# A change to a kernel

A Trainium2 kernel in raw Bass. Each change is traced through the code before it is run; then its result is given, and at the end why.

## The inputs

From the reference program:

~~~python
D_MODEL = 1024
BATCH = 1
SEQ = 1024
DEPTH = 2
CHUNK = 64
EPS = 1e-6
NEG = -1e30
TINY = 1e-30
N_BRANCH = 3
BR_WIDTH = D_MODEL // 2
A_HEADS = 4
A_DK = BR_WIDTH // A_HEADS
A_DV = BR_WIDTH // A_HEADS
B_HEADS = 8
B_KV_HEADS = 2
B_HD = BR_WIDTH // B_HEADS
B_GROUP = B_HEADS // B_KV_HEADS
B_ROT = B_HD // 4
ROPE_THETA = 500000.0
WINDOW = 128
WIN_PREV_CHUNKS = WINDOW // CHUNK - 1
C_HEADS = 4
C_DK = BR_WIDTH // C_HEADS
C_DV = BR_WIDTH // C_HEADS
CONV_W = 4
SPLIT_SIZES = (
    A_HEADS * A_DK, A_HEADS * A_DK, A_HEADS * A_DV, BR_WIDTH,
    B_HEADS * B_HD, B_KV_HEADS * B_HD, B_KV_HEADS * B_HD, BR_WIDTH,
    2 * C_HEADS * C_DK, C_HEADS * C_DV, 2 * C_HEADS, C_HEADS * C_DV, BR_WIDTH,
)
N_IN = sum(SPLIT_SIZES)
kernel_name = "hybrid_hgrn2_swa_mlstm_gated"
_drawn_inputs = setup_inputs
def setup_inputs(seed: int = 0) -> dict:
    key = jax.random.key(seed)
    ks = jax.random.split(key, 16)
    f32 = jnp.float32
    nrm = lambda k, shp, sc: jax.random.normal(k, shp, f32) * sc
    f_bias = jnp.broadcast_to(jnp.linspace(3.0, 6.0, C_HEADS, dtype=f32), (DEPTH, C_HEADS))
    mlstm_gate_b = jnp.concatenate([nrm(ks[8], (DEPTH, C_HEADS), 0.1),
                                    f_bias + nrm(ks[9], (DEPTH, C_HEADS), 0.1)], axis=-1)
    return {
        "x": nrm(ks[0], (BATCH, SEQ, D_MODEL), 1.0),
        "norm_g": 1.0 + nrm(ks[1], (DEPTH, D_MODEL), 0.02),
        "w_in": nrm(ks[2], (DEPTH, D_MODEL, N_IN), D_MODEL ** -0.5),
        "conv_w": nrm(ks[3], (DEPTH, CONV_W, 2 * C_HEADS * C_DK), CONV_W ** -0.5),
        "conv_b": nrm(ks[4], (DEPTH, 2 * C_HEADS * C_DK), 0.01),
        "hgrn_lb": nrm(ks[5], (DEPTH, A_HEADS * A_DK), 0.5),
        "hgrn_norm_g": 1.0 + nrm(ks[6], (DEPTH, A_DV), 0.02),
        "attn_sinks": nrm(ks[7], (DEPTH, B_HEADS), 0.5),
        "mlstm_gate_b": mlstm_gate_b,
        "mlstm_norm_g": 1.0 + nrm(ks[10], (DEPTH, C_HEADS * C_DV), 0.02),
        "w_mg": nrm(ks[11], (DEPTH, D_MODEL, N_BRANCH * D_MODEL), D_MODEL ** -0.5),
        "b_mg": nrm(ks[12], (DEPTH, N_BRANCH * D_MODEL), 0.01),
        "w_br": nrm(ks[13], (DEPTH, N_BRANCH, BR_WIDTH, D_MODEL), BR_WIDTH ** -0.5),
        "w_out": nrm(ks[14], (DEPTH, D_MODEL, D_MODEL), D_MODEL ** -0.5),
        "final_g": 1.0 + nrm(ks[15], (D_MODEL,), 0.02),
    }
def setup_inputs(seed=0):
    import zlib
    import numpy as np
    out = dict(_drawn_inputs(seed))
    spreads = {}
    factors = {'norm_g': 3.284,
     'conv_b': 32.382,
     'hgrn_lb': 3.288,
     'hgrn_norm_g': 6.184,
     'attn_sinks': 64.0,
     'mlstm_norm_g': 8.0,
     'b_mg': 8.0,
     'final_g': 8.196}
    for name, (base, spread) in spreads.items():
        noise = np.random.default_rng([zlib.crc32(name.encode()), seed]).standard_normal(out[name].shape)
        drawn = base * np.exp(spread * noise) if base else spread * noise
        out[name] = __import__('jax').numpy.asarray(drawn.astype(out[name].dtype))
    for name, factor in factors.items():
        out[name] = (out[name] * factor).astype(out[name].dtype)
    return out
~~~

## The kernel

This version passes the check below. Parts that the changes do not touch are left out, as marked.

~~~python
from contextlib import ExitStack
import numpy as np
import concourse.bass as bass
from concourse import mybir
F32 = mybir.dt.float32
F32R = mybir.dt.float32r
I32 = mybir.dt.int32
ALU = mybir.AluOpType
ACT = mybir.ActivationFunctionType
AX = mybir.AxisListType.X
P = 128
DEPTH = 2
D = 1024
T = 1024
KB = D // P
NT = T // P
HALF = 512
HEADS = 4
BR = 512
CHUNK = 64
EPS = 1e-6
# ... lines 22 to 27 left out
AQ, AF, AI, AZ, BQ, BK, BV, BZ = 0, 512, 1024, 1536, 2048, 2560, 2688, 2816
CQ, CK, CV, CIF, CO, CZ = 3328, 3840, 4352, 4864, 4872, 5384
RING = 3
BEHIND = (2, 2, 3)
C_ID, C_ONE, C_ROT, C_NEG, C_LVL = 0, 128, 256, 384, 512
C_COS = C_LVL + 64 * LEVELS
C_SIN = C_COS + T
C_END = C_SIN + T
R_CW, R_CB, R_LB, R_CG, R_AG, R_NG, R_FG, R_END = 0, 64, 80, 88, 96, 98, 114, 122
# ... lines 37 to 42 left out
        self.sem, self.first, self.per, self.by = sem, first, per, by
        self.layer = sum(per.get(p, 0) * n for p, n in PHASES.items())
    def at(self, here, k):
        phase, layer, index = here
        before = 0
        for p, n in PHASES.items():
            if p == phase:
                break
            before += self.per.get(p, 0) * n
        assert self.first + before + k > 0, "a wait against a register's value stays positive"
        value = layer * (self.layer * self.by) + (self.first + before + k) * self.by
        if self.per.get(phase, 0) and not (isinstance(index, int) and index == 0):
            value = value + index * (self.per[phase] * self.by)
        return self.sem, value
def constants():
# ... lines 58 to 77 left out
    cos, sin = np.ones((P, T), np.float32), np.zeros((P, T), np.float32)
# ... lines 79 to 89 left out
def tiles(ap):
    return ap.rearrange("p (t c) -> p t c", c=P)
def build(nc, x, norm_g, w_in, conv_w, conv_b, hgrn_lb, hgrn_norm_g, attn_sinks, mlstm_gate_b,
          mlstm_norm_g, w_mg, b_mg, w_br, w_out, final_g, consts, dups, out):
    ctx = ExitStack()
    with ctx:
# ... lines 96 to 102 left out
        whi = [place(f"w_hi{s}", D, F32R) for s in range(RING)]
        wlo = [place(f"w_lo{s}", D, F32R) for s in range(RING)]
        hhi = place("h_hi", KB * T, F32R).rearrange("p (k t) -> p k t", k=KB)
        hlo = place("h_lo", KB * T, F32R).rearrange("p (k t) -> p k t", k=KB)
        slots_at = base[0]
        slots = place("slots", 23 * T).rearrange("p (s t) -> p s t", t=T)
        uhi = place("u_hi", 4 * T, F32R, slots_at + 4 * T * 4).rearrange("p (k t) -> p k t", k=4)
        ulo = place("u_lo", 4 * T, F32R, slots_at + 8 * T * 4).rearrange("p (k t) -> p k t", k=4)
        cst = place("constant_table", C_END)
        prm = place("parameter_columns", R_END)
        bmg = place("b_mg_columns", DEPTH * 24)
        hp = place("head_parameters", 16)
        ng = place("norm_g_columns", KB)
        sinks_all = place("sinks_everywhere", 16)
        sinks = place("sink_columns", 8)
# ... lines 118 to 121 left out
        small = place("small", 16 * 5)
        gb = place("gate_bias", 2)
        assert base[0] <= nc.sbuf_usable_end, base[0] - nc.sbuf_usable_end
        ident = cst[:, C_ID:C_ID + P]
        ones = cst[:, C_ONE:C_ONE + P]
        rotm = cst[:, C_ROT:C_ROT + P]
        negm = cst[:, C_NEG:C_NEG + P]
        cos, sin = cst[:, C_COS:C_COS + T], cst[:, C_SIN:C_SIN + T]
        def S(n):
            return slots[:, n, :]
        aq, ak, avt, cq, ck, cvt, bq, z0, z1, z2 = (S(n) for n in range(10))
        ast, cst_v = avt, cvt
        W = [S(10 + n) for n in range(9)]
        kd = [S(19), S(20)]
        vtok, vsh = S(21), S(22)
        xs = slots[:, 0:8, :]
        us = slots[:, 0:4, :]
        mg = slots[:, 12:20, :]
        ga = [S(20), S(21)]
        gt = S(22)
        psum = ctx.enter_context(nc.psum_tensor("psum", [P, 8 * HALF], F32))
        dense = [psum[:, 0:T], psum[:, T:2 * T]]
        mb = [psum[:, 2 * T + n * HALF:2 * T + (n + 1) * HALF] for n in range(4)]
        m01, m23 = psum[:, 2 * T:3 * T], psum[:, 3 * T:4 * T]
# ... lines 146 to 149 left out
        def event(name, first=0, by=1, **per):
            return Event(ctx.enter_context(nc.semaphore(name)), first, per, by)
        landed = [event(f"w_landed{s}", by=16, pro=1, head=(4, 4, 3)[s], merge=1, out=(1, 1, 0)[s]) for s in range(RING)]
# ... lines 153 to 173 stand in the diff
        k_cos = event("k_duplicate_read", pro=4)
        kd_done = event("keys_ready", pro=2)
        v_copied = event("v_copied", pro=1)
        v_t = event("v_transposed", pro=1)
        v_tok = event("v_by_token", pro=1)
        v_sh = event("v_shifted", first=1, by=16, pro=2)
# ... lines 180 to 188 left out
        r_in = event("rows_reloaded", by=16, pro=3)
# ... lines 190 to 273 left out
        br_taken = event("branch_taken", first=1, merge=2)
        m_hi = event("merged_hi", join=KB)
        m_lo = event("merged_lo", join=KB)
        xo_in = [event("x_old_landed0", by=16, out=1), event("x_old_landed1", by=16, out=1)]
        x_dst = event("x_stored", by=16, pro=1)
# ... lines 279 to 286 stand in the diff
            own[name] = event(name + "_step", **per)
# ... lines 288 to 293 stand in the diff
            for ev in events:
                eng.sem_inc(ev.sem, ev.first * ev.by)
        def plain(eng):
            eng.sem_inc(passed, 1)
        def layers(eng, pro, head, mid, branch, merge, join, outs, calm=False):
            with eng.Fori(0, DEPTH, 1) as layer:
                pro(("pro", layer, 0), layer)
                if calm:
                    plain(eng)
                with eng.Fori(0, 2, 1) as g:
                    with eng.Fori(0, 2, 1) as j:
                        i = g * 2 + j
                        head(("head", layer, i), layer, i, g)
                mid(("mid", layer, 0), layer)
                if calm:
                    plain(eng)
                with eng.Fori(0, 3, 1) as b:
                    branch(("branch", layer, b), ("merge", layer, b * 4), b)
                    if calm:
                        plain(eng)
                    with eng.Fori(0, 4, 1) as d:
                        merge(("merge", layer, b * 4 + d), layer, b, d)
                join(("join", layer, 0), layer)
                if calm:
# ... lines 318 to 323 stand in the diff
        def _(sp):
            def load(here, j, src):
                sp.wait_ge(*split.at(here, j - BEHIND[min(j, 2)] + 1))
                s = j % RING
# ... lines 328 to 335 stand in the diff
                    load(here, j, cols(w_in, layer, i * P + c0))
            def merge(here, layer, b, d):
                for j in range(2):
                    load(here, j, cols(w_mg, layer, b * D + d * 256 + j * P))
                src = w_br[bass.ds(layer, 1), bass.ds(b, 1), :, bass.ds(d * 256, 256)]
                load(here, 2, src.rearrange("l b (k p) n -> p (l b k) n", p=P))
            def outs(here, layer, e):
# ... lines 343 to 348 stand in the diff
            step = own["pool"]
            def halve(here, j):
                s = j % RING
                pool.wait_ge(*landed[s].at(here, j // RING + 1))
                pool.wait_ge(*block_done.at(here, j - BEHIND[min(j, 2)] + 1))
                plain(pool)
                pool.tensor_copy(whi[s], raw[s]).then_inc(step.sem, 1)
                pool.wait_ge(*step.at(here, j + 1))
                pool.tensor_tensor(wlo[s], raw[s], whi[s].bitcast(F32), ALU.subtract).then_inc(split.sem, 1)
            def body(n):
                def run(here, *rest):
# ... lines 360 to 366 stand in the diff
                for n in range(n0, n1):
                    ins = pe.transpose(dst[:, (n - n0) * P:(n - n0 + 1) * P], src[:, n * P:(n + 1) * P], ident)
                return ins
            def project(here, j, kk, hi, lo, dst, w0=0, step=P):
                s = j % RING
                for half in range(2):
                    t = slice(half * HALF, (half + 1) * HALF)
                    n = 0
                    for k in range(kk):
                        w = slice(k * step + w0, k * step + w0 + P)
                        for ww, xx in ((whi[s], hi), (wlo[s], hi), (whi[s], lo)):
# ... lines 378 to 427 stand in the diff
            def head(here, layer, i, g):
                def dense_block(j):
                    wait_block(here, j, j % 2, j // 2)
                    project(here, j, KB, hhi, hlo, dense[j % 2]).then_inc(block_done.sem, 1)
# ... lines 432 to 525 left out
                transposes(ck, m01).then_inc(c_kt.sem, 1)
# ... lines 527 to 557 left out
            def merge(here, layer, b, d):
                for j in range(2):
                    wait_block(here, j, j, 0)
                    project(here, j, KB, hhi, hlo, dense[j]).then_inc(block_done.sem, 1)
                pe.wait_ge(*split.at(here, 3))
                pe.wait_ge(*u_lo.at(("branch", layer, b), 4))
# ... lines 564 to 582 stand in the diff
                    ins = pe.transpose(dense[n % 2][:, k * P:(k + 1) * P], xs[:, k, n * P:(n + 1) * P], ident)
                ins.then_inc(fin_t.sem, 1)
        @block.scalar
        def _(act):
            step = own["act"]
            LNEXP = "natural_log_exp_and_others"
# ... lines 589 to 595 stand in the diff
                (rows[R_CG:R_CG + 8, 0:P], mlstm_norm_g.rearrange("l (j c) -> (l j) c", c=P)),
                (rows[R_AG:R_AG + 2, 0:P], hgrn_norm_g),
                (rows[R_NG:R_NG + 16, 0:P], norm_g.rearrange("l (j c) -> (l j) c", c=P)),
                (rows[R_FG:R_FG + 8, 0:P], final_g.rearrange("(j c) -> j c", c=P)),
                (rows[0:DEPTH * 24, P:2 * P], b_mg.rearrange("l (j c) -> (l j) c", c=P)),
                (sinks_all, attn_sinks.rearrange("(o l) h -> o (l h)", o=1).partition_broadcast(P)),
# ... lines 602 to 617 stand in the diff
                    n[0] += 1
                    act.wait_ge(*step.at(here, n[0]))
# ... lines 620 to 629 stand in the diff
                mine()
# ... lines 631 to 651 stand in the diff
                act.activation(W[5][0:4, :], W[4][0:4, :], ACT.Abs).then_inc(step.sem, 1)
                mine()
# ... lines 654 to 659 stand in the diff
                mine()
                act.activation(W[5][0:4, :], W[5][0:4, :], ACT.Exp).then_inc(r_exp.sem, 1)
                act.wait_ge(*r_exp.at(here, 1))
                act.wait_ge(*r_dec.at(here, 1))
# ... lines 664 to 669 stand in the diff
                    act.dma_start(z0[0:32, (kind - 3) * P:(kind - 2) * P],
                                  row_d[kind].rearrange("h (t c) -> (h t) c", c=P)).then_inc(r_in.sem, 16)
                act.dma_start(dec, dec_d.partition_broadcast(P)).then_inc(r_in.sem, 16)
            def head(here, layer, i, g):
# ... lines 674 to 677 left out
                def empty(j, ev, dst, func, **kw):
                    act.wait_ge(*block_done.at(here, j + 1))
                    act.activation(dst, dense[j % 2], func, **kw).then_inc(ev.sem, 1)
                def emptied_by(ev, j):
                    act.wait_ge(*ev.at(here, 1))
                    act.sem_inc(emptied[j % 2].sem, 1)
# ... lines 684 to 691 left out
                for q in range(4):
                    act.wait_ge(*b_d.at(here, q + 1))
                    p = W[q // 2][:, (q % 2) * HALF:(q % 2 + 1) * HALF]
                    act.activation(p, p, ACT.Exp).then_inc(b_e.sem, 1)
                    act.activation(small[:, 32 + 4 * q:36 + 4 * q], small[:, 16 + 4 * q:20 + 4 * q], ACT.Exp).then_inc(step.sem, 1)
# ... lines 697 to 699 left out
                for q in range(4):
                    act.wait_ge(*b_pt.at(here, q + 1))
                    act.activation(W[2 + q // 2][:, (q % 2) * HALF:(q % 2 + 1) * HALF], mb[q], ACT.Copy).then_inc(b_ptc.sem, 1)
# ... lines 703 to 706 left out
                act.dma_start(u_d[1, bass.ds(i, 1)].rearrange("o p t -> p (o t)"), W[8]).then_inc(b_st.sem, 16)
                act.wait_ge(*a_f.at(here, 1))
                act.activation(W[0], W[0], ACT.Ln).then_inc(a_ln.sem, 1)
# ... lines 710 to 753 left out
                act.activation(W[5], m23, ACT.Copy).then_inc(c_vtok.sem, 1)
                act.wait_ge(*c_dx.at(here, 1))
                act.activation(W[0], W[0], ACT.Exp).then_inc(c_dm.sem, 1)
                act.wait_ge(*a_done.at(here, 1))
                act.dma_start(u_d[0, bass.ds(i, 1)].rearrange("o p t -> p (o t)"), W[8]).then_inc(a_stored.sem, 16)
# ... lines 759 to 762 left out
                act.activation(W[3], m01, ACT.Abs).then_inc(c_ab.sem, 1)
                act.wait_ge(*c_mx.at(here, 1))
                act.activation(W[3], W[3], ACT.Ln).then_inc(step.sem, 1)
                mine()
                act.activation(W[3], W[3], ACT.Exp, scale=-1.0).then_inc(c_r.sem, 1)
                act.wait_ge(*c_h.at(here, 1))
                act.activation(W[4], W[8], ACT.Square).then_inc(c_sq.sem, 1)
                act.wait_ge(*c_ss.at(here, 1))
                act.activation(W[3], m01, ACT.Ln, bias=EPS, scale=1.0 / P).then_inc(step.sem, 1)
                mine()
                act.activation(W[3], W[3], ACT.Exp, scale=-0.5).then_inc(c_rs.sem, 1)
                act.wait_ge(*c_done.at(here, 1))
                act.dma_start(u_d[2, bass.ds(i, 1)].rearrange("o p t -> p (o t)"), W[8]).then_inc(c_stored.sem, 16)
                assert n[0] == OWN["act"]["head"], n
            def branch(here, merging, b):
# ... lines 778 to 780 left out
                act.wait_ge(*block_done.at(merging, 0))
                act.wait_ge(*u_lo.at(here, 0))
                act.dma_start(us, u_d[bass.ds(b, 1)].rearrange("b k p t -> p (b k) t")).then_inc(u_in.sem, 16)
                act.wait_ge(*u_in.at(here, 1))
                for k in range(4):
                    act.activation(uhi[:, k, :], us[:, k, :], ACT.Copy).then_inc(u_hi.sem, 1)
            def merge(here, layer, b, d):
                for j in range(2):
                    act.wait_ge(*block_done.at(here, j + 1))
                    act.wait_ge(*br_taken.at(here, 0))
                    act.activation(ga[j], dense[j], ACT.Sigmoid, bias=bmg[:, bass.ds(layer * 24 + b * 8 + d * 2 + j, 1)]).then_inc(g_sig.sem, 1)
# ... lines 792 to 824 stand in the diff
        @block.vector
        def _(dve):
# ... lines 827 to 835 left out
                assert n[0] == OWN["dve"][phase], (phase, n)
            def told(here, ins, ev, k):
# ... lines 838 to 902 stand in the diff
                f, lf, cum, m, a, ig, wend = W[4][0:4, :], W[6][0:4, :], W[1][0:4, :], W[7][0:4, :], W[8][0:4, :], W[3][0:4, :], W[5][0:4, :]
                link(dve.tensor_scalar(lf, f, 0.0, None, ALU.min))
                dve.wait_ge(*r_abs.at(here, 1))
                link(dve.tensor_tensor(lf, lf, wend, ALU.subtract))
# ... lines 907 to 911 left out
                link(dve.tensor_tensor(ig, ig, cum, ALU.subtract))
                link(dve.tensor_tensor(tiles(wend), tiles(ig), tiles(a)[:, :, P - 1:P].to_broadcast([4, NT, P]), ALU.add))
                link(dve.tensor_copy(lf[:, 0:P], a[:, 0:P]))
                told(here, dve.tensor_tensor(tiles(lf)[:, 1:NT, :], tiles(a)[:, 1:NT, :],
# ... lines 916 to 928 stand in the diff
                for w in range(4):
                    plain(dve)
                    link(dve.tensor_copy(hp[:, 2 * w:2 * w + 2], prm[:, bass.ds(layer * 32 + i + w * 8, 5)][:, 0:5:4]))
# ... lines 932 to 942 left out
                dve.wait_ge(*v_sh.at(("head", layer, 0), 0))
# ... lines 944 to 1033 left out
                def taps(j, ev, dst, col, out_ev):
                    dve.wait_ge(*ev.at(here, 1))
                    src = dense[j % 2]
# ... lines 1037 to 1142 left out
            def mid(here, layer):
                dve.wait_ge(*c_stored.at(here, 0))
                dve.memset(slots[:, 12:20, :], 0.0).then_inc(cleared.sem, 1)
                dve.wait_ge(*cleared.at(("branch", layer, 0), 0))
            def branch(here, merging, b):
                for k in range(4):
                    dve.wait_ge(*u_hi.at(here, k + 1))
                    dve.tensor_tensor(ulo[:, k, :], us[:, k, :], uhi[:, k, :].bitcast(F32), ALU.subtract).then_inc(u_lo.sem, 1)
            def merge(here, layer, b, d):
                n, link = counted(here)
                for j in range(2):
# ... lines 1154 to 1156 left out
                    else:
                        dve.wait_ge(*block_done.at(here, 3))
                    link(dve.tensor_tensor(gt, ga[j], (m01, m23)[j], ALU.mult))
                    dst = slots[:, bass.ds(d * 2 + (12 + j), 1), :].rearrange("p o t -> p (o t)")
                    told(here, dve.tensor_tensor(dst, dst, gt, ALU.add), br_taken, j + 1)
                tally("merge", n)
            def join(here, layer):
# ... lines 1164 to 1169 stand in the diff
                    dve.wait_ge(*xo_in[j].at(here, 1))
# ... lines 1171 to 1188 stand in the diff
    import concourse.bacc as bacc
    from concourse.bass_utils import run_bass_kernel_spmd
    nc = bacc.Bacc("TRN2", target_bir_lowering=False, num_devices=1)
# ... lines 1192 to 1197 left out
~~~

## The check

Each version is built for the chip and then run in the instruction-level simulator with its race detector on. The run must end, and the outputs must be finite and agree with the reference within bounds. A version can fail by a data race, a semaphore race, a deadlock, NaN or inf, wrong values, a read of memory that it has not written, or a refusal by the build. The simulator fills memory that was never written with NaN and refuses most reads of bytes that still belong to an earlier tile.

## Change 1, to the kernel above

~~~diff
--- before.py
+++ after.py
@@ -153,21 +153,24 @@
         split = event("w_split", first=2, pro=3, head=11, merge=3, out=2)
         block_done = event("block_done", first=2, pro=3, head=11, merge=3, out=2)
         emptied = [event("dense0_emptied", first=1, pro=2, head=6, merge=1, out=1),
-                   event("dense1_emptied", first=1, pro=1, head=5, merge=1, out=1)]
+                   event("dense1_emptied", first=1, pro=2, head=5, merge=1, out=1)]
+        ident_in = event("identity_landed", by=16)
         setup_in = event("setup_landed", by=16)
+        table_in = event("tables_landed", by=16)
         setup_t = event("setup_transposed")
         setup_c = event("setup_copied")
-        x_in = [event("x_landed0", by=16), event("x_landed1", by=16)]
+        x_in = [event(f"x_landed{n}", by=16) for n in range(4)]
         x_t = event("x_transposed")
         x_c = event("x_copied")
         x_ready = event("x_ready", first=1, out=2)
-        sq = event("squared", pro=8)
-        sq_sum = event("squares_summed", pro=8)
+        sq = event("squared", first=NT, out=2)
+        sum_cleared = event("sum_cleared", join=1)
+        sq_sum = event("squares_summed", first=NT, out=2)
         ssq = event("sum_broadcast", pro=1)
         rstd = event("rstd_ready", pro=1)
         hn = event("h_normalised", pro=8)
         h_hi = event("h_hi_ready", pro=8)
-        h_lo = event("h_lo_ready", pro=8)
+        h_lo = [event("h_lo_even_ready", pro=4), event("h_lo_odd_ready", pro=4)]
         dup_in = event("dups_landed", by=16, pro=1)
         k_copied = event("k_copied", pro=1)
         k_rot = event("k_duplicated", pro=4)
@@ -279,8 +282,8 @@
         fin = event("final_step")
         fin_t = event("final_transposed")
         fin_c = event("final_copied")
-        fin_a = event("final_log")
-        y_out = [event("y_stored0", by=16), event("y_stored1", by=16)]
+        fin_g = event("final_g_landed", by=16)
+        y_out = [event(f"y_stored{n}", by=16) for n in range(4)]
         passed = ctx.enter_context(nc.semaphore("waits_passed"))
         own = {}
         for name, per in OWN.items():
@@ -288,6 +291,8 @@
         block = ctx.enter_context(nc.Block())
         def once(ev, k):
             return ev.sem, (ev.first + k) * ev.by
+        def early(ev, k):
+            return ev.sem, k * ev.by
         def last(ev, k=0):
             return ev.sem, (ev.first + DEPTH * ev.layer + k) * ev.by
         def begin(eng, *events):
@@ -318,6 +323,8 @@
                     plain(eng)
                 with eng.Fori(0, 4, 1) as e:
                     outs(("out", layer, e), layer, e)
+        def wait_lo(eng, here, k):
+            eng.wait_ge(*h_lo[k % 2].at(here, k // 2 + 1))
         def nothing(*_):
             pass
         @block.sync
@@ -328,8 +335,12 @@
                 sp.dma_start(raw[s].rearrange("p (k n) -> p k n", k=src.shape[1]), src).then_inc(landed[s].sem, 16)
             def cols(w, layer, c0, n=P):
                 return w[bass.ds(layer, 1), :, bass.ds(c0, n)].rearrange("l (k p) n -> p (l k) n", p=P)
+            for n in range(NT):
+                if n >= 4:
+                    sp.wait_ge(*once(x_t, n - 3))
+                sp.dma_start(W[1 + n % 4], x[0, n * P:(n + 1) * P, :]).then_inc(x_in[n % 4].sem, 16)
             def pro(here, layer):
-                for j, c0 in enumerate((BK, BV, CIF)):
+                for j, c0 in enumerate((CIF, BK, BV)):
                     load(here, j, cols(w_in, layer, c0))
             def head(here, layer, i, g):
                 for j, c0 in enumerate((BQ, BZ, AQ, AF, AI, CQ, CK, CV, AZ, CO, CZ)):
@@ -343,6 +354,13 @@
                 for j in range(2):
                     load(here, j, cols(w_out, layer, e * 256 + j * P))
             layers(sp, pro, head, nothing, nothing, merge, nothing, outs)
+            sp.wait_ge(*m_lo.at(("join", DEPTH - 1, 0), KB))
+            sp.dma_start(mg[:, 0, :], final_g.rearrange("(o c) -> o c", o=1).partition_broadcast(P)).then_inc(fin_g.sem, 16)
+            for n in range(NT):
+                sp.wait_ge(*once(fin_c, n + 1))
+                sp.dma_start(out[0, n * P:(n + 1) * P, :], W[4 + n % 4]).then_inc(y_out[n % 4].sem, 16)
+            for n in range(4):
+                sp.wait_ge(*once(y_out[n], 2))
         @block.gpsimd
         def _(pool):
             begin(pool, split)
@@ -360,7 +378,15 @@
                     for j in range(n):
                         halve(here, j)
                 return run
-            layers(pool, body(3), body(11), nothing, nothing, body(3), nothing, body(2))
+            def pro(here, layer):
+                halve(here, 0)
+                halve(here, 1)
+                for k in range(1, KB, 2):
+                    pool.wait_ge(*h_hi.at(here, k + 1))
+                    plain(pool)
+                    pool.tensor_tensor(hlo[:, k, :], W[4 + k % 4], hhi[:, k, :].bitcast(F32), ALU.subtract).then_inc(h_lo[1].sem, 1)
+                halve(here, 2)
+            layers(pool, pro, body(11), nothing, nothing, body(3), nothing, body(2))
         @block.tensor
         def _(pe):
             def transposes(src, dst, n0=0, n1=NT):
@@ -378,50 +404,66 @@
                             ins = pe.matmul(dst[:, t], ww[:, w], xx[:, k, t], start=(n == 0), stop=(n == 3 * kk - 1))
                             n += 1
                 return ins
+            def project_landing(j, dst, ready):
+                s = j % RING
+                for k in range(KB):
+                    ready(k)
+                    w = slice(k * P, (k + 1) * P)
+                    for half in range(2):
+                        t = slice(half * HALF, (half + 1) * HALF)
+                        for n, (ww, xx) in enumerate(((whi[s], hhi), (wlo[s], hhi), (whi[s], hlo))):
+                            ins = pe.matmul(dst[:, t], ww[:, w], xx[:, k, t], start=(k == 0 and n == 0), stop=(k == KB - 1 and n == 2))
+                return ins
             def wait_block(here, j, d, k):
                 pe.wait_ge(*split.at(here, j + 1))
                 pe.wait_ge(*emptied[d].at(here, k))
             begin(pe, block_done)
-            pe.wait_ge(*once(setup_in, 12))
-            pe.transpose(m01[:, 0:R_END], W[8][0:R_END, 0:P], ident[0:R_END, 0:R_END])
-            pe.transpose(m01[:, 128:128 + DEPTH * 24], W[8][0:DEPTH * 24, P:2 * P], ident[0:DEPTH * 24, 0:DEPTH * 24]).then_inc(setup_t.sem, 1)
+            pe.wait_ge(*once(ident_in, 1))
             for n in range(NT):
-                pe.wait_ge(*once(x_in[n % 2], n // 2 + 1))
+                pe.wait_ge(*once(x_in[n % 4], n // 4 + 1))
                 if n >= 2:
                     pe.wait_ge(*once(x_c, n - 1))
+                    pe.wait_ge(*early(sq, n - 1))
                 dst = dense[n % 2]
-                src = W[n % 2]
+                src = W[1 + n % 4]
                 for k in range(KB):
                     ins = pe.transpose(dst[:, k * P:(k + 1) * P], src[:, k * P:(k + 1) * P], ident)
                 ins.then_inc(x_t.sem, 1)
+                if n == 3:
+                    pe.wait_ge(*once(setup_in, 11))
+                    pe.transpose(m01[:, 0:R_END], W[8][0:R_END, 0:P], ident[0:R_END, 0:R_END])
+                    pe.transpose(m01[:, 128:128 + DEPTH * 24], W[8][0:DEPTH * 24, P:2 * P], ident[0:DEPTH * 24, 0:DEPTH * 24]).then_inc(setup_t.sem, 1)
             pe.wait_ge(*once(x_c, NT))
+            pe.wait_ge(*once(setup_c, 2))
             def pro(here, layer):
-                pe.wait_ge(*sq_sum.at(here, 8))
+                def duplicate(g, r):
+                    dst = (m01, m23)[r]
+                    for half in range(2):
+                        ins = pe.matmul(dst[:, half * HALF:(half + 1) * HALF], z2[:, (2 * r + g) * P:(2 * r + g + 1) * P],
+                                        W[0][:, half * HALF:(half + 1) * HALF], start=True, stop=True)
+                    ins.then_inc(k_rot.sem, 1)
+                pe.wait_ge(*sq_sum.at(here, 0))
                 for half in range(2):
                     ins = pe.matmul(m01[:, half * HALF:(half + 1) * HALF], ones, W[0][:, half * HALF:(half + 1) * HALF], start=True, stop=True)
                 ins.then_inc(ssq.sem, 1)
-                pe.wait_ge(*h_lo.at(here, 8))
                 wait_block(here, 0, 0, 0)
-                project(here, 0, KB, hhi, hlo, dense[0]).then_inc(block_done.sem, 1)
+                project_landing(0, dense[0], lambda k: wait_lo(pe, here, k)).then_inc(block_done.sem, 1)
                 wait_block(here, 1, 1, 0)
                 project(here, 1, KB, hhi, hlo, dense[1]).then_inc(block_done.sem, 1)
+                wait_block(here, 2, 0, 1)
+                project(here, 2, KB, hhi, hlo, dense[0]).then_inc(block_done.sem, 1)
                 pe.wait_ge(*k_copied.at(here, 1))
                 pe.wait_ge(*dup_in.at(here, 1))
-                for g in range(2):
-                    for r in range(2):
-                        if g:
-                            pe.wait_ge(*k_cos.at(here, r + 1))
-                        dst = (m01, m23)[r]
-                        for half in range(2):
-                            ins = pe.matmul(dst[:, half * HALF:(half + 1) * HALF], z2[:, (2 * r + g) * P:(2 * r + g + 1) * P],
-                                            W[0][:, half * HALF:(half + 1) * HALF], start=True, stop=True)
-                        ins.then_inc(k_rot.sem, 1)
-                wait_block(here, 2, 0, 1)
-                project(here, 2, KB, hhi, hlo, dense[0]).then_inc(block_done.sem, 1)
+                duplicate(0, 0)
+                duplicate(0, 1)
                 pe.wait_ge(*v_copied.at(here, 1))
+                pe.wait_ge(*emptied[1].at(here, 1))
+                transposes(W[2], dense[1]).then_inc(v_t.sem, 1)
+                for r in range(2):
+                    pe.wait_ge(*k_cos.at(here, r + 1))
+                    duplicate(1, r)
+                pe.wait_ge(*r_in.at(here, 3))
                 pe.wait_ge(*k_cos.at(here, 4))
-                transposes(W[2], m01).then_inc(v_t.sem, 1)
-                pe.wait_ge(*r_in.at(here, 3))
                 plain(pe)
                 pe.transpose(mb[2][:, 0:32], z0[0:32, 0:P], ident[0:32, 0:32])
                 pe.transpose(mb[2][:, 32:64], z0[0:32, P:2 * P], ident[0:32, 0:32]).then_inc(r_t.sem, 1)
@@ -564,19 +606,19 @@
                 pe.wait_ge(*br_taken.at(here, 0))
                 project(here, 2, 4, uhi, ulo, m01, 0, 256).then_inc(br_done.sem, 1)
                 project(here, 2, 4, uhi, ulo, m23, P, 256).then_inc(block_done.sem, 1)
-            def join(here, layer):
-                pe.wait_ge(*m_lo.at(here, KB))
             def outs(here, layer, e):
-                for j in range(2):
-                    wait_block(here, j, j, 0)
-                    project(here, j, KB, hhi, hlo, dense[j]).then_inc(block_done.sem, 1)
-            layers(pe, pro, head, nothing, nothing, merge, join, outs, True)
-            pe.wait_ge(*once(fin, 8))
-            for half in range(2):
-                ins = pe.matmul(m01[:, half * HALF:(half + 1) * HALF], ones, W[0][:, half * HALF:(half + 1) * HALF], start=True, stop=True)
-            ins.then_inc(ssq.sem, 1)
-            pe.wait_ge(*once(fin, 16))
+                wait_block(here, 0, 0, 0)
+                project_landing(0, dense[0], lambda k: pe.wait_ge(*m_lo.at(("join", layer, 0), k + 1))).then_inc(block_done.sem, 1)
+                wait_block(here, 1, 1, 0)
+                project(here, 1, KB, hhi, hlo, dense[1]).then_inc(block_done.sem, 1)
+            layers(pe, pro, head, nothing, nothing, merge, nothing, outs, True)
+            pe.wait_ge(*last(x_ready))
             for n in range(NT):
+                if n == 2:
+                    pe.wait_ge(*last(sq_sum))
+                    for t in range(NT):
+                        ins = pe.matmul(m01[:, 2 * t:2 * t + 2], W[0][:, t * P:(t + 1) * P], ones[:, 0:2], start=True, stop=True)
+                    ins.then_inc(ssq.sem, 1)
                 if n >= 2:
                     pe.wait_ge(*once(fin_c, n - 1))
                 for k in range(KB):
@@ -589,7 +631,6 @@
             begin(act, *emptied, b_st, a_stored, c_stored, v_sh)
             rows = W[8]
             loads = [
-                (cst, consts),
                 (rows[R_CW:R_CW + 64, 0:P], conv_w.rearrange("l w (j c) -> (l w j) c", c=P)),
                 (rows[R_CB:R_CB + 16, 0:P], conv_b.rearrange("l (j c) -> (l j) c", c=P)),
                 (rows[R_LB:R_LB + 8, 0:P], hgrn_lb.rearrange("l (j c) -> (l j) c", c=P)),
@@ -602,16 +643,19 @@
                 (gb[0:8, 0:1], mlstm_gate_b[0:1, :].rearrange("l h -> h l")),
                 (gb[0:8, 1:2], mlstm_gate_b[1:2, :].rearrange("l h -> h l")),
             ]
+            act.dma_start(cst[:, 0:2 * P], consts[:, 0:2 * P]).then_inc(ident_in.sem, 16)
             for dst, src in loads:
                 act.dma_start(dst, src).then_inc(setup_in.sem, 16)
+            act.dma_start(cst[:, 2 * P:C_END], consts[:, 2 * P:C_END]).then_inc(table_in.sem, 16)
             act.preload_act_table_set(LNEXP)
-            act.wait_ge(*once(setup_c, 4))
-            act.activation(prm[:, R_LB:R_LB + 8], small[:, 16:24], ACT.Exp).then_inc(setup_c.sem, 1)
             for n in range(NT):
+                act.wait_ge(*once(x_t, n + 1))
                 if n >= 2:
-                    act.wait_ge(*once(x_t, n - 1))
-                act.dma_start(W[n % 2], x[0, n * P:(n + 1) * P, :]).then_inc(x_in[n % 2].sem, 16)
-            act.wait_ge(*once(x_c, NT))
+                    act.wait_ge(*early(sq_sum, n - 1))
+                act.activation(W[5 + n % 2], dense[n % 2], ACT.Square).then_inc(sq.sem, 1)
+                if n == 3:
+                    act.wait_ge(*once(setup_c, 4))
+                    act.activation(prm[:, R_LB:R_LB + 8], small[:, 16:24], ACT.Exp).then_inc(setup_c.sem, 1)
             def pro(here, layer):
                 n = [0]
                 def mine():
@@ -620,10 +664,6 @@
                 act.wait_ge(*x_ready.at(here, 0))
                 act.dma_start(x_d.rearrange("k p t -> p k t"), xs).then_inc(x_dst.sem, 16)
                 act.dma_start(z2[:, 0:4 * P], dups).then_inc(dup_in.sem, 16)
-                for k in range(KB):
-                    if k >= 2:
-                        act.wait_ge(*sq_sum.at(here, k - 1))
-                    act.activation(W[1 + k % 2], xs[:, k, :], ACT.Square).then_inc(sq.sem, 1)
                 act.preload_act_table_set(LNEXP)
                 act.wait_ge(*ssq.at(here, 1))
                 act.activation(W[3], m01, ACT.Ln, bias=EPS, scale=1.0 / D).then_inc(step.sem, 1)
@@ -631,21 +671,9 @@
                 act.activation(W[3], W[3], ACT.Exp, scale=-0.5).then_inc(rstd.sem, 1)
                 for k in range(KB):
                     act.wait_ge(*hn.at(here, k + 1))
-                    act.activation(hhi[:, k, :], W[4 + k % 2], ACT.Copy).then_inc(h_hi.sem, 1)
-                act.wait_ge(*h_lo.at(here, 8))
-                act.wait_ge(*block_done.at(here, 1))
-                act.activation(W[0], dense[0], ACT.Copy).then_inc(k_copied.sem, 1)
-                act.wait_ge(*k_copied.at(here, 1))
-                act.sem_inc(emptied[0].sem, 1)
-                act.wait_ge(*block_done.at(here, 2))
-                act.activation(W[2], dense[1], ACT.Copy).then_inc(v_copied.sem, 1)
-                act.wait_ge(*v_copied.at(here, 1))
-                act.sem_inc(emptied[1].sem, 1)
-                act.wait_ge(*v_t.at(here, 1))
-                act.activation(vtok, m01, ACT.Copy).then_inc(v_tok.sem, 1)
-                act.wait_ge(*v_tok.at(here, 1))
-                act.dma_start(vsh[0:64, 0:7 * P], vtok[64:128, 0:7 * P]).then_inc(v_sh.sem, 16)
-                act.dma_start(vsh[64:128, 0:7 * P], vtok[0:64, P:8 * P]).then_inc(v_sh.sem, 16)
+                    act.activation(hhi[:, k, :], W[4 + k % 4], ACT.Copy).then_inc(h_hi.sem, 1)
+                wait_lo(act, here, KB - 2)
+                wait_lo(act, here, KB - 1)
                 act.wait_ge(*if_copied.at(here, 1))
                 act.dma_start(W[4][0:4, :], W[3][4:8, :]).then_inc(f_moved.sem, 16)
                 act.wait_ge(*f_moved.at(here, 1))
@@ -654,6 +682,10 @@
                 act.activation(W[5][0:4, :], W[5][0:4, :], ACT.Exp, scale=-1.0).then_inc(step.sem, 1)
                 mine()
                 act.activation(W[5][0:4, :], W[5][0:4, :], ACT.Ln, bias=1.0).then_inc(r_abs.sem, 1)
+                act.wait_ge(*block_done.at(here, 2))
+                act.activation(W[0], dense[1], ACT.Copy).then_inc(k_copied.sem, 1)
+                act.wait_ge(*k_copied.at(here, 1))
+                act.sem_inc(emptied[1].sem, 1)
                 act.wait_ge(*r_sums.at(here, 1))
                 act.activation(W[6][0:4, :], W[6][0:4, :], ACT.Exp).then_inc(r_inter.sem, 1)
                 act.activation(W[7][0:4, :], W[7][0:4, :], ACT.Exp, scale=-1.0).then_inc(step.sem, 1)
@@ -664,6 +696,16 @@
                 for kind, src in enumerate((W[8], W[6], W[7], W[3], W[5])):
                     act.dma_start(row_d[kind], src[0:4, :]).then_inc(r_out.sem, 16)
                 act.dma_start(dec_d.rearrange("o (h t) -> (o h) t", h=HEADS), small[0:4, 0:NT]).then_inc(r_out.sem, 16)
+                act.wait_ge(*block_done.at(here, 3))
+                act.activation(W[2], dense[0], ACT.Copy).then_inc(v_copied.sem, 1)
+                act.wait_ge(*v_copied.at(here, 1))
+                act.sem_inc(emptied[0].sem, 1)
+                act.wait_ge(*v_t.at(here, 1))
+                act.activation(vtok, dense[1], ACT.Copy).then_inc(v_tok.sem, 1)
+                act.wait_ge(*v_tok.at(here, 1))
+                act.sem_inc(emptied[1].sem, 1)
+                act.dma_start(vsh[0:64, 0:7 * P], vtok[64:128, 0:7 * P]).then_inc(v_sh.sem, 16)
+                act.dma_start(vsh[64:128, 0:7 * P], vtok[0:64, P:8 * P]).then_inc(v_sh.sem, 16)
                 act.wait_ge(*r_out.at(here, 6))
                 act.wait_ge(*x_dst.at(here, 1))
                 for kind in (3, 4):
@@ -792,33 +834,23 @@
                     act.wait_ge(*g_sig.at(here, j + 1))
                     act.sem_inc(emptied[j].sem, 1)
             def join(here, layer):
-                act.wait_ge(*br_taken.at(here, 0))
                 for k in range(KB):
+                    act.wait_ge(*br_taken.at(("merge", layer, 8 + k // 2), k % 2 + 1))
                     act.activation(hhi[:, k, :], mg[:, k, :], ACT.Copy).then_inc(m_hi.sem, 1)
             def outs(here, layer, e):
                 for j in range(2):
                     act.wait_ge(*emptied[j].at(here, 0))
                     act.dma_start(S(8 + j), x_d[bass.ds(e * 2 + j, 1)].rearrange("k p t -> p (k t)")).then_inc(xo_in[j].sem, 16)
+                for j in range(2):
+                    act.wait_ge(*x_ready.at(here, j + 1))
+                    act.wait_ge(*sq_sum.at(here, j - 1))
+                    act.activation(S(20 + j), slots[:, bass.ds(e * 2 + j, 1), :].rearrange("p o t -> p (o t)"), ACT.Square).then_inc(sq.sem, 1)
             layers(act, pro, head, nothing, branch, merge, join, outs)
-            act.wait_ge(*last(x_ready))
-            for k in range(KB):
-                if k >= 2:
-                    act.wait_ge(*once(fin, k - 1))
-                act.activation(W[1 + k % 2], xs[:, k, :], ACT.Square).then_inc(sq.sem, 1)
             act.preload_act_table_set(LNEXP)
             act.wait_ge(*last(ssq, 1))
-            act.activation(W[3], m01, ACT.Ln, bias=EPS, scale=1.0 / D).then_inc(fin_a.sem, 1)
-            act.wait_ge(*once(fin_a, 1))
-            act.activation(W[3], W[3], ACT.Exp, scale=-0.5).then_inc(rstd.sem, 1)
-            for n in range(NT):
-                act.wait_ge(*once(fin_t, n + 1))
-                if n >= 2:
-                    act.wait_ge(*once(y_out[n % 2], n // 2))
-                act.activation(W[5 + n % 2], dense[n % 2], ACT.Copy).then_inc(fin_c.sem, 1)
-                act.wait_ge(*once(fin_c, n + 1))
-                act.dma_start(out[0, n * P:(n + 1) * P, :], W[5 + n % 2]).then_inc(y_out[n % 2].sem, 16)
-            act.wait_ge(*once(y_out[0], 4))
-            act.wait_ge(*once(y_out[1], 4))
+            act.activation(small[:, 0:NT], m01[:, 0:2 * NT].rearrange("p (t o) -> p t o", o=2)[:, :, 0], ACT.Ln, bias=EPS, scale=1.0 / D).then_inc(fin.sem, 1)
+            act.wait_ge(*once(fin, 1))
+            act.activation(small[:, 0:NT], small[:, 0:NT], ACT.Exp, scale=-0.5).then_inc(rstd.sem, 1)
             act.wait_ge(*last(a_stored))
             act.wait_ge(*last(b_st))
             act.wait_ge(*last(c_stored))
@@ -838,65 +870,56 @@
                 ins.then_inc(ev.sem, 1)
                 dve.wait_ge(*ev.at(here, k))
             begin(dve, b_done, a_done, c_done, br_taken, u_lo)
-            dve.wait_ge(*once(setup_t, 1))
-            dve.tensor_copy(prm, m01[:, 0:R_END]).then_inc(setup_c.sem, 1)
-            dve.tensor_copy(bmg, m01[:, 128:128 + DEPTH * 24]).then_inc(setup_c.sem, 1)
-            dve.wait_ge(*once(setup_c, 2))
-            dve.tensor_tensor(small[:, 0:4], prm[:, R_LB:R_LB + 4], prm[:, R_LB + 4:R_LB + 8], ALU.max).then_inc(setup_c.sem, 1)
-            dve.wait_ge(*once(setup_c, 3))
-            lb3 = prm[:, R_LB:R_LB + 8].rearrange("p (l h) -> p l h", l=2)
-            mx3 = small[:, 0:4].unsqueeze(1).to_broadcast([P, 2, 4])
-            dve.tensor_tensor(small[:, 16:24].rearrange("p (l h) -> p l h", l=2), lb3, mx3, ALU.subtract).then_inc(setup_c.sem, 1)
-            dve.wait_ge(*once(setup_c, 5))
-            e0, e1 = prm[:, R_LB:R_LB + 4], prm[:, R_LB + 4:R_LB + 8]
-            k = [5]
-            def then(ins):
-                k[0] += 1
-                ins.then_inc(setup_c.sem, 1)
-                dve.wait_ge(*once(setup_c, k[0]))
-            then(dve.tensor_tensor(small[:, 0:4], e0, e1, ALU.add))
-            then(dve.reciprocal(small[:, 4:8], small[:, 0:4]))
-            then(dve.tensor_tensor(small[:, 8:12], e0, small[:, 4:8], ALU.mult))
-            then(dve.tensor_tensor(small[:, 12:16], e1, small[:, 4:8], ALU.mult))
-            then(dve.tensor_tensor(small[:, 0:4], small[:, 8:12], small[:, 12:16], ALU.add))
-            then(dve.tensor_tensor(e0, small[:, 8:12], small[:, 8:12], ALU.subtract))
-            then(dve.tensor_tensor(e1, small[:, 0:4], small[:, 8:12], ALU.subtract))
-            for h in range(2):
-                r = slice(h * CHUNK, (h + 1) * CHUNK)
-                then(dve.tensor_copy(sinks[r, :], sinks_all[r, :].rearrange("p (c h) -> p c h", h=2)[:, :, h]))
+            def parameters():
+                dve.wait_ge(*once(setup_t, 1))
+                dve.tensor_copy(prm, m01[:, 0:R_END]).then_inc(setup_c.sem, 1)
+                dve.tensor_copy(bmg, m01[:, 128:128 + DEPTH * 24]).then_inc(setup_c.sem, 1)
+                dve.wait_ge(*once(setup_c, 2))
+                dve.tensor_tensor(small[:, 0:4], prm[:, R_LB:R_LB + 4], prm[:, R_LB + 4:R_LB + 8], ALU.max).then_inc(setup_c.sem, 1)
+                dve.wait_ge(*once(setup_c, 3))
+                lb3 = prm[:, R_LB:R_LB + 8].rearrange("p (l h) -> p l h", l=2)
+                mx3 = small[:, 0:4].unsqueeze(1).to_broadcast([P, 2, 4])
+                dve.tensor_tensor(small[:, 16:24].rearrange("p (l h) -> p l h", l=2), lb3, mx3, ALU.subtract).then_inc(setup_c.sem, 1)
+                dve.wait_ge(*once(setup_c, 5))
+                e0, e1 = prm[:, R_LB:R_LB + 4], prm[:, R_LB + 4:R_LB + 8]
+                k = [5]
+                def then(ins):
+                    k[0] += 1
+                    ins.then_inc(setup_c.sem, 1)
+                    dve.wait_ge(*once(setup_c, k[0]))
+                then(dve.tensor_tensor(small[:, 0:4], e0, e1, ALU.add))
+                then(dve.reciprocal(small[:, 4:8], small[:, 0:4]))
+                then(dve.tensor_tensor(small[:, 8:12], e0, small[:, 4:8], ALU.mult))
+                then(dve.tensor_tensor(small[:, 12:16], e1, small[:, 4:8], ALU.mult))
+                then(dve.tensor_tensor(small[:, 0:4], small[:, 8:12], small[:, 12:16], ALU.add))
+                then(dve.tensor_tensor(e0, small[:, 8:12], small[:, 8:12], ALU.subtract))
+                then(dve.tensor_tensor(e1, small[:, 0:4], small[:, 8:12], ALU.subtract))
+                for h in range(2):
+                    r = slice(h * CHUNK, (h + 1) * CHUNK)
+                    then(dve.tensor_copy(sinks[r, :], sinks_all[r, :].rearrange("p (c h) -> p c h", h=2)[:, :, h]))
             for n in range(NT):
                 dve.wait_ge(*once(x_t, n + 1))
                 dve.tensor_copy(xs[:, :, n * P:(n + 1) * P], dense[n % 2].rearrange("p (k c) -> p k c", c=P)).then_inc(x_c.sem, 1)
+                dve.wait_ge(*early(sq, n + 1))
+                dve.tensor_reduce(W[0][:, n * P:(n + 1) * P], W[5 + n % 2].rearrange("p (k c) -> p c k", c=P), AX, ALU.add).then_inc(sq_sum.sem, 1)
+                if n == 3:
+                    parameters()
             dve.wait_ge(*once(x_c, NT))
             dve.sem_inc(x_ready.sem, 1)
+            dve.wait_ge(*once(table_in, 1))
             def pro(here, layer):
                 n, link = counted(here)
                 plain(dve)
                 link(dve.tensor_copy(ng, prm[:, bass.ds(layer * KB + R_NG, KB)]))
-                for k in range(KB):
-                    dve.wait_ge(*sq.at(here, k + 1))
-                    if k == 0:
-                        ins = dve.tensor_copy(W[0], W[1])
-                    else:
-                        ins = dve.tensor_tensor(W[0], W[0], W[1 + k % 2], ALU.add)
-                    told(here, ins, sq_sum, k + 1)
                 dve.wait_ge(*rstd.at(here, 1))
                 for k in range(KB):
-                    if k >= 2:
-                        dve.wait_ge(*h_hi.at(here, k - 1))
-                        dve.wait_ge(*h_lo.at(here, k - 1))
-                    ins = dve.scalar_tensor_tensor(W[4 + k % 2], xs[:, k, :], ng[:, k:k + 1], W[3], ALU.mult, ALU.mult)
+                    if k >= 4:
+                        wait_lo(dve, here, k - 4)
+                    ins = dve.scalar_tensor_tensor(W[4 + k % 4], xs[:, k, :], ng[:, k:k + 1], W[3], ALU.mult, ALU.mult)
                     told(here, ins, hn, k + 1)
-                    if k:
+                    if k % 2:
                         lo(here, k - 1)
-                lo(here, KB - 1)
-                for g in range(2):
-                    dve.wait_ge(*k_rot.at(here, 2 * g + 1))
-                    told(here, dve.tensor_tensor(kd[g], m01, cos, ALU.mult), k_cos, 2 * g + 1)
-                    dve.wait_ge(*k_rot.at(here, 2 * g + 2))
-                    told(here, dve.tensor_tensor(W[1], m23, sin, ALU.mult), k_cos, 2 * g + 2)
-                    told(here, dve.tensor_tensor(kd[g], kd[g], W[1], ALU.add), kd_done, g + 1)
-                dve.wait_ge(*block_done.at(here, 3))
+                dve.wait_ge(*block_done.at(here, 1))
                 told(here, dve.tensor_scalar(W[3][0:8, :], dense[0][0:8, :], gb[0:8, bass.ds(layer, 1)], None, ALU.add), if_copied, 1)
                 dve.sem_inc(emptied[0].sem, 1)
                 dve.wait_ge(*f_moved.at(here, 1))
@@ -916,13 +939,19 @@
                                              tiles(m)[:, 0:NT - 1, P - 1:P].to_broadcast([4, NT - 1, P]), ALU.add), r_sums, 1)
                 dve.wait_ge(*r_inter.at(here, 1))
                 told(here, dve.tensor_copy(small[0:4, 0:NT], tiles(lf)[:, :, P - 1]), r_dec, 1)
+                for g in range(2):
+                    dve.wait_ge(*k_rot.at(here, 2 * g + 1))
+                    told(here, dve.tensor_tensor(kd[g], m01, cos, ALU.mult), k_cos, 2 * g + 1)
+                    dve.wait_ge(*k_rot.at(here, 2 * g + 2))
+                    told(here, dve.tensor_tensor(z1, m23, sin, ALU.mult), k_cos, 2 * g + 2)
+                    told(here, dve.tensor_tensor(kd[g], kd[g], z1, ALU.add), kd_done, g + 1)
                 dve.wait_ge(*r_t.at(here, 1))
                 link(dve.tensor_copy(bcol, mb[2][:, 0:32]))
                 told(here, dve.tensor_copy(wcol, mb[2][:, 32:64]), r_col, 1)
                 tally("pro", n)
             def lo(here, k):
                 dve.wait_ge(*h_hi.at(here, k + 1))
-                dve.tensor_tensor(hlo[:, k, :], W[4 + k % 2], hhi[:, k, :].bitcast(F32), ALU.subtract).then_inc(h_lo.sem, 1)
+                dve.tensor_tensor(hlo[:, k, :], W[4 + k % 4], hhi[:, k, :].bitcast(F32), ALU.subtract).then_inc(h_lo[0].sem, 1)
             def head(here, layer, i, g):
                 n, link = counted(here)
                 dve.wait_ge(*c_done.at(here, 0))
@@ -1164,6 +1193,7 @@
                 for k in range(KB):
                     dve.wait_ge(*m_hi.at(here, k + 1))
                     dve.tensor_tensor(hlo[:, k, :], mg[:, k, :], hhi[:, k, :].bitcast(F32), ALU.subtract).then_inc(m_lo.sem, 1)
+                told(here, dve.memset(W[0], 0.0), sum_cleared, 1)
             def outs(here, layer, e):
                 for j in range(2):
                     dve.wait_ge(*block_done.at(here, j + 1))
@@ -1171,18 +1201,16 @@
                     dst = slots[:, bass.ds(e * 2 + j, 1), :].rearrange("p o t -> p (o t)")
                     told(here, dve.tensor_tensor(dst, dense[j], S(8 + j), ALU.add), x_ready, j + 1)
                     dve.sem_inc(emptied[j].sem, 1)
+                    dve.wait_ge(*sq.at(here, j + 1))
+                    told(here, dve.tensor_tensor(W[0], W[0], S(20 + j), ALU.add), sq_sum, j + 1)
             layers(dve, pro, head, mid, branch, merge, join, outs, True)
-            for k in range(KB):
-                dve.wait_ge(*last(sq, k + 1))
-                if k == 0:
-                    ins = dve.tensor_copy(W[0], W[1])
-                else:
-                    ins = dve.tensor_tensor(W[0], W[0], W[1 + k % 2], ALU.add)
-                ins.then_inc(fin.sem, 1)
-                dve.wait_ge(*once(fin, k + 1))
             dve.wait_ge(*last(rstd, 1))
-            for k in range(KB):
-                dve.scalar_tensor_tensor(xs[:, k, :], xs[:, k, :], prm[:, R_FG + k:R_FG + k + 1], W[3], ALU.mult, ALU.mult).then_inc(fin.sem, 1)
+            dve.wait_ge(*once(fin_g, 1))
+            for n in range(NT):
+                dve.wait_ge(*once(fin_t, n + 1))
+                if n >= 4:
+                    dve.wait_ge(*once(y_out[n % 4], n // 4))
+                dve.scalar_tensor_tensor(W[4 + n % 4], dense[n % 2], small[:, n:n + 1], mg[:, 0, :], ALU.mult, ALU.mult).then_inc(fin_c.sem, 1)
 _INS = ["x", "norm_g", "w_in", "conv_w", "conv_b", "hgrn_lb", "hgrn_norm_g", "attn_sinks", "mlstm_gate_b",
         "mlstm_norm_g", "w_mg", "b_mg", "w_br", "w_out", "final_g"]
 def kernel(**inputs):
~~~

### Trace

1. Hunks in order.
- Events: `emptied[1]` pro becomes 2. New `ident_in`, `table_in`, `sum_cleared`, `fin_g`. Four `x_in` and four `y_out`. `sq` and `sq_sum` move from pro to first=8, out=2. `h_lo` is split into even and odd.
- SP: loads x into W[1..4], takes blocks as CIF, BK, BV, and stores the output.
- Pool: odd `hlo` blocks.
- PE: `project_landing`, reordered prologue, `m_lo` waits per block, and a per-token final sum in m01.
- ACT: squares dense in setup and the x slots into S(20), S(21) in outs; later K and V copies; V leaves from dense[1].
- DVE: `parameters()` at n==3, sums by `tensor_reduce`, four hn buffers, z1 for the sine product, final scaling from PSUM.

2. x loading. SP waits `once(x_t, n - 3)` for n>=4. At n=4 that is 1, so transpose 0 has released W[1]; at n=7 it is 4, releasing W[4]. `x_in[n % 4]` reaches 16 and then 32, and the second DMA is issued only after PE consumed the first, so increments of two flights do not mix on one semaphore.

3. Setup counts. `loads` had 12 entries; the table leaves and 11 remain, matching `once(setup_in, 11)`. PE's identity lies in columns 0..127 and ones in 128..255, both under `ident_in`. The later columns are waited for by DVE on `table_in` before its prologue. PE's first head follows `k_cos`, which DVE posts after that wait, so PE's rotation matrix is ordered too.

4. Setup loop. PE at n=2 waits x_c>=1 and sq>=1, so both readers of dense[0] are finished. ACT at n=2 waits sq_sum>=1 before rewriting W[5]. DVE at n=3 enters `parameters()`, needing setup_t. PE posts it after x_t 4 without waiting on DVE beyond x_c 2 or on ACT beyond sq 2. ACT posts the Exp at setup_c 4, giving 5. At n=4 PE needs x_c 3 and sq 3, already posted. No cycle. `wait_ge(*once(setup_c, 2))` protects m01 before the broadcast sum.

5. Do the two readers of dense collide? ACT's `act.activation(W[5 + n % 2], dense[n % 2], ACT.Square)` and DVE's `tensor_copy(xs..., dense[n % 2]...)` both follow x_t n+1, with nothing between them. They read the same two banks in all four quadrants. The Trainium skill's PSUM page says simultaneous ScalarE and VectorE reads of one bank and quadrant raise a collision on silicon. So a hardware hazard stands. The check is a simulator with a race detector; two reads change no byte, and no printed line shows that it rejects them. This remains the largest open risk.

6. Sum arithmetic. The dense columns are (k c); the view `p c k` reduced over k gives W[0][feature, token] for 128 tokens. Eight slices fill W[0]. `sq_sum.at(pro, 0)` is 8 for layer 0 and 16 for layer 1, matching 8 in setup and 8 in each outs. `sum_cleared` zeroes W[0] before the outs additions.

7. Could W[0]'s memset hit live data? W[0] is slot 10, and `ulo` covers slots 8..11. DVE's last merge waits `block_done.at(here, 3)`, after PE's last ulo read. Closed.

8. hn buffers. Before k=4 DVE waits even count 1, before k=5 odd count 1, before k=7 odd count 2. DVE's `lo(k-1)` at odd k covers 0, 2, 4, 6; Pool covers 1, 3, 5, 7. Each follows h_hi, so ACT's read is over too. Four increments per semaphore match pro=4. Pool finishes its first two halvings first, and those depend only on earlier blocks and weights. No ring of waits arises.

9. Prologue PE. Block 0 goes to dense[0]; DVE empties it (count 1). Block 2 waits for that and ACT empties it (count 2). Block 1 uses dense[1]; ACT's K copy gives count 1, which V's transposes wait for, and the vtok copy gives count 2. ACT runs the gate logarithm, K, the row results, then V. DVE's row work needs no PE result after block 0, so ACT reaches V. PE's duplicate(1, r) waits k_cos 1 and 2; the mb[2] transposes wait k_cos 4. Banks are free each time.

10. Row scratch against hn. DVE rewrites W[7] after `block_done` 1, for which PE waited on every h_lo, Pool's last read included. ACT's DMA to W[4] follows both `wait_lo` calls. OWN totals: the counts of `mine()` and `link` are unchanged in pro.

11. z1 as new scratch. It is slot 8; its earlier reader is DVE in outs, and x_d's store covers slots 0..7. The last read, `kd[g] + z1`, comes after k_cos 4, so PE may enter the head before it. Whatever writes z1 first in head 0 must be ordered after kd_done. The deciding head lines are left out, so this stays unproven either way.

12. Join. ACT overwrites hhi[0] after merge 8. PE's b=2, d=3 still reads hhi at that count, but ACT's own merge d=3 has waited block_done 2, after both hhi projections; the third projection reads only uhi and ulo. Indices 8+k//2 and k%2+1 name the addition that finished mg[k]. hlo follows m_hi.

13. Outs. S(20+j) is rewritten after `sq_sum.at(here, j - 1)`, the same j of the previous e. DVE waits sq after posting x_ready, and ACT waits x_ready, so progress holds. PE's block 0 takes m_lo one at a time; start is set once per half, each half its own 512-column bank, so no group clears another's bits.

14. End. last(x_ready) is 17, last(sq_sum) is 24, last(ssq, 1) and last(rstd, 1) are 3. The sum is issued at n=2 before any fin_c wait, so DVE's rstd wait is met. The final matmuls write disjoint two-column results with no accumulation across them, so repeated starts in a bank do no harm. small[:, n] is per token; mg[:, 0] holds final_g along columns, loaded after m_lo KB, when slot 12's readers are done. DVE has one PSUM tensor input. Output buffer reuse at n=4 waits y_out 1, and SP waits for 2 on all four.

15. Weighing. Counts, reuse and progress close wherever printed. Two places stay open: the unordered pair of PSUM reads in setup, and z1's next writer. Neither is shown as a conflicting write in printed code. The riskiest new access that does close is the early hhi write in join, closed by ACT's `block_done.at(here, j + 1)`. A narrow pass is forecast, with a race as the likeliest failure.

Verdict before the run: it passes the check (chance of passing: 57 in 100).

### Result

The version failed with a data race.

~~~text
PsumBankConflict: PSUM bank conflict (core 0): Activation READ(psum) and the earlier DVE READ(psum) both use PSUM bank 0, partitions 0-31, and nothing orders them: the earlier instruction is DVE instruction #1 and engine Activation is only synchronized with DVE instructions through #0.
Prior Instruction I-3193 : DVE TensorCopy wait:S[x_transposed]>=1 out=[dt.float32@slots_60_set:[[23552, 128], [1024, 8], [1, 128]]] in=[dt.float32@psum_set:[[4096, 128], [1, 1024]]]  update:S[x_copied]++1
Current Instruction I-2537 : ACT Activation wait:S[x_transposed]>=1 out=[dt.float32@slots_60_set+15360:[[23552, 128], [1, 1024]]] in=[dt.float32@psum_set:[[4096, 128], [1, 1024]], 0, 1, 0] func=ActivationFunctionType.Square  update:S[squared]++1
~~~

## Trying a fix

Step 5 found this fault. At n = 0, after `x_transposed` reaches 1, the DVE TensorCopy (instruction #1) and the Activation Square both read bank 0. Activation knows DVE only through #0, so it needs a wait on `x_copied`, the count that copy posts.

~~~diff
--- before.py
+++ after.py
@@ -651,4 +651,5 @@
             for n in range(NT):
                 act.wait_ge(*once(x_t, n + 1))
+                act.wait_ge(*once(x_c, n + 1))
                 if n >= 2:
                     act.wait_ge(*early(sq_sum, n - 1))
~~~

Each Square now follows the DVE copy of the same tile, and PE already waits for both readers before rewriting the banks. DVE posts `x_c` n+1 before it waits for `sq` n+1, so no cycle forms, also at n = 3 around `parameters()`. No count changes. The remaining risk is a fault hidden so far: the next writer of `z1` in the first head stands on left-out lines. Chance of passing: 73 in 100.

The patched version passed the check.

The pass confirms that the wait on `x_c` orders the two readers; the patched version was not run on a chip. It cures the fault and keeps the whole change. Given up is the overlap of the copy and the square of one tile. ACT's older `x_t` wait is now implied. Moving DVE's `early(sq, n + 1)` wait ahead of its copy would order the pair the other way round; that was not run.

## Why change 1 failed

The deciding rule comes from the message and from the Trainium skill's page on PSUM: two different engines must not use one bank and quadrant at once, reads against reads included. A wait by both readers on PE's `x_t` count does not order them with each other.

In the kernel before the change only DVE read dense in the setup loop; ACT squared `xs[:, k, :]` in SBUF.

On a chip. A chip would be harmed if the reads overlap: that page gives ScalarE-read with VectorE-read raising `PSUM_COLLISION` on 20 of 20 executes, with colliding reads mostly returning wrong data. This kernel on a chip was not run.

The trace in hindsight. Step 5 found the exact pair and cited the right rule, then let it go: "two reads change no byte, and no printed line shows that it rejects them". It assumed that the check judges only conflicting writes. The check's printed list names a data race and no PSUM bank conflict, so the remark about printed lines was true; but a hazard on silicon between accesses shown to be unordered was reason enough to forecast a failure. Step 15 repeated the error with "Neither is shown as a conflicting write in printed code".

Step 4 holds as far as it goes: PE's waits on `x_c` and `sq` order PE after both readers, but they do not order the readers with each other.

Step 14's counts hold: `last(x_ready)` is 1 + 2·8 = 17, `last(sq_sum)` is 8 + 16 = 24. Step 11's doubt about z1 did not come true: the patched version keeps z1 and passed.

To carry over. When a change lets a second engine read or write a PSUM bank and quadrant that another engine also uses, check that the two accesses are ordered with each other. This holds for reads against reads, and also where the columns differ. A common wait on the producer leaves two readers free to collide, even though neither writes.
